# A change to a kernel

A Trainium2 kernel in Tile. Each change is traced through the code before it is run; then its result is given, and at the end why.

## The inputs

From the reference program:

~~~python
D_MODEL = 1024
BATCH = 1
SEQ = 1024
DEPTH = 2
N_MIXERS = 2
N_POOL_LAYERS = (DEPTH + 1) // 2
N_GDN_LAYERS = DEPTH // 2
PLE_DIM = 256
D_FF = 4 * D_MODEL
POOL_WINDOWS = (2, 4, 8, 16)
N_POOL_GROUPS = len(POOL_WINDOWS)
POOL_GROUP = D_MODEL // N_POOL_GROUPS
GDN_HEADS = 8
GDN_HEAD_DIM = 128
GDN_KEY_DIM = GDN_HEADS * GDN_HEAD_DIM
GDN_VAL_DIM = GDN_HEADS * GDN_HEAD_DIM
GDN_CONV_DIM = 2 * GDN_KEY_DIM + GDN_VAL_DIM
GDN_IN_DIM = GDN_CONV_DIM + GDN_VAL_DIM + 2 * GDN_HEADS
CONV_WIDTH = 4
CHUNK = 64
DEEPNORM_ALPHA = (2.0 * DEPTH) ** 0.25
DEEPNORM_BETA = (8.0 * DEPTH) ** -0.25
LN_EPS = 1e-5
RMS_EPS = 1e-6
L2_EPS = 1e-6
kernel_name = "pool_gdn_deepnorm_hybrid"
_drawn_inputs = setup_inputs
def setup_inputs(seed: int = 0) -> dict:
    key = jax.random.key(seed)
    ks = jax.random.split(key, 20)
    f32 = jnp.float32
    nrm = lambda k, s: jax.random.normal(k, s, f32)
    dt = jnp.exp(jax.random.uniform(ks[9], (N_GDN_LAYERS, GDN_HEADS), f32,
                                    math.log(1e-3), math.log(1e-1)))
    return {
        "x": nrm(ks[0], (BATCH, SEQ, D_MODEL)),
        "p": nrm(ks[1], (DEPTH, BATCH, SEQ, PLE_DIM)),
        "ln_gain": 1.0 + 0.02 * nrm(ks[2], (DEPTH, 2, D_MODEL)),
        "ln_bias": 0.02 * nrm(ks[3], (DEPTH, 2, D_MODEL)),
        "pool_w": nrm(ks[4], (N_POOL_LAYERS, N_POOL_GROUPS, POOL_GROUP, POOL_GROUP)) * (POOL_GROUP ** -0.5) * DEEPNORM_BETA,
        "pool_b": 0.02 * nrm(ks[5], (N_POOL_LAYERS, N_POOL_GROUPS, POOL_GROUP)),
        "pool_scale": 1.0 + 0.1 * nrm(ks[6], (N_POOL_LAYERS, D_MODEL)),
        "gdn_w_in": nrm(ks[7], (N_GDN_LAYERS, D_MODEL, GDN_IN_DIM)) * (D_MODEL ** -0.5),
        "gdn_conv": nrm(ks[8], (N_GDN_LAYERS, CONV_WIDTH, GDN_CONV_DIM)) * (CONV_WIDTH ** -0.5),
        "gdn_a_log": jnp.log(jax.random.uniform(ks[10], (N_GDN_LAYERS, GDN_HEADS), f32, 1.0, 16.0)),
        "gdn_dt_bias": dt + jnp.log(-jnp.expm1(-dt)),
        "gdn_norm_w": 1.0 + 0.02 * nrm(ks[11], (N_GDN_LAYERS, GDN_HEAD_DIM)),
        "gdn_w_out": nrm(ks[12], (N_GDN_LAYERS, GDN_VAL_DIM, D_MODEL)) * (GDN_VAL_DIM ** -0.5) * DEEPNORM_BETA,
        "mlp_w1": nrm(ks[13], (DEPTH, D_MODEL, D_FF)) * (D_MODEL ** -0.5),
        "mlp_w2": nrm(ks[14], (DEPTH, D_FF, D_MODEL)) * (D_FF ** -0.5) * DEEPNORM_BETA,
        "ple_gate_w": nrm(ks[15], (DEPTH, D_MODEL, D_MODEL)) * (D_MODEL ** -0.5),
        "ple_gate_b": 0.02 * nrm(ks[16], (DEPTH, D_MODEL)),
        "ple_proj": nrm(ks[17], (DEPTH, PLE_DIM, D_MODEL)) * (PLE_DIM ** -0.5),
    }
def setup_inputs(seed=0):
    import zlib
    import numpy as np
    out = dict(_drawn_inputs(seed))
    spreads = {}
    factors = {'pool_b': 3.969, 'gdn_a_log': 2.749, 'gdn_norm_w': 8.0, 'ple_gate_b': 8.0}
    for name, (base, spread) in spreads.items():
        noise = np.random.default_rng([zlib.crc32(name.encode()), seed]).standard_normal(out[name].shape)
        drawn = base * np.exp(spread * noise) if base else spread * noise
        out[name] = __import__('jax').numpy.asarray(drawn.astype(out[name].dtype))
    for name, factor in factors.items():
        out[name] = (out[name] * factor).astype(out[name].dtype)
    return out
~~~

## The kernel

This version passes the check below. Parts that the changes do not touch are left out, as marked.

~~~python
from contextlib import ExitStack
import concourse.bass as bass
import concourse.tile as tile
from concourse import mybir
from concourse._compat import with_exitstack
F32 = mybir.dt.float32
F32R = mybir.dt.float32r
BF16 = mybir.dt.bfloat16
I32 = mybir.dt.int32
AF = mybir.ActivationFunctionType
ALU = mybir.AluOpType
AX = mybir.AxisListType
P = 128
S = 1024
D = 1024
H = 8
WINDOWS = (2, 4, 8, 16)
# ... lines 18 to 26 left out
def trunk(ctx: ExitStack, tc: tile.TileContext, io: dict):
    nc = tc.nc
    V, A, G, T = nc.vector, nc.scalar, nc.gpsimd, nc.tensor
    const = ctx.enter_context(tc.tile_pool(name="const", bufs=1))
    big = ctx.enter_context(tc.tile_pool(name="big", bufs=10))
    wsm = ctx.enter_context(tc.tile_pool(name="wsm", bufs=2))
    rawp = ctx.enter_context(tc.tile_pool(name="rawp", bufs=3))
    tmp = ctx.enter_context(tc.tile_pool(name="tmp", bufs=6))
    psum = ctx.enter_context(tc.tile_pool(name="psum", bufs=8, space=bass.MemoryType.PSUM))
    dram = ctx.enter_context(tc.tile_pool(name="dram", bufs=1, space=bass.MemoryType.DRAM))
    uid = [0]
    def nm(s):
        uid[0] += 1
        return f"{s}_{uid[0]}"
    def new_big(dt, s):
        return big.tile([P, 4096], dt, tag="big", name=nm(s))
    def new_ps():
        return psum.tile([P, 512], F32, tag="ps", name=nm("ps"))
    def new_tmp(dt=F32, s="tmp"):
        return tmp.tile([P, 512], dt, tag="tmp", name=nm(s))
    def new_raw():
        return rawp.tile([P, 1024], F32, tag="raw", name=nm("raw"))
    h4 = lambda ap: ap.rearrange("p (h c) -> p h c", h=4)
    ps4 = lambda: h4(new_ps())
    def split(hi, lo, src):
        A.copy(hi, src)
        V.tensor_tensor(lo, src, hi.bitcast(F32), ALU.subtract)
    def mm3(ps, lh, ll, rh, rl, first, last, more=False):
        T.matmul(ps, lh, rh, start=first, stop=False, skip_group_check=more)
        T.matmul(ps, lh, rl, start=False, stop=False, skip_group_check=more)
        T.matmul(ps, ll, rh, start=False, stop=last, skip_group_check=more)
    def load_wsm(src, pool=None):
        raw = new_raw()
        nc.sync.dma_start(raw, src)
        wh, wl = ((pool or wsm).tile([P, 8, P], F32R, tag="raw" if pool else s, name=nm(s)) for s in ("wh", "wl"))
        split(wh, wl, raw.rearrange("p (k c) -> p k c", k=8))
        return wh, wl
    def load_ba():
        raw = new_raw().rearrange("p (k c) -> p k c", k=8)
# ... lines 66 to 78 left out
        for _ in range(3):
# ... lines 80 to 82 left out
    def new_stats():
        st = const.tile([P, 8, 16], F32, tag="lnsm", name=nm("lnsm"), bufs=2)
# ... lines 85 to 89 left out
        A.activation(junk, y, AF.Square, bias=nmu, accum_out=ss)
# ... lines 91 to 100 left out
        for _ in range(1 if root else 3):
# ... lines 102 to 110 left out
    def transpose_split(y, x, t):
        xh, xl, o = x[0][t // 4], x[1][t // 4], (t % 4) * P
# ... lines 113 to 131 left out
    def fetch_w(src, nh, kk):
        raw = new_raw().rearrange("p (k c) -> p k c", k=2)
# ... lines 134 to 139 left out
        for kk in range(4):
# ... lines 141 to 143 left out
    def gate_logits(x, wk, gb, t, nh):
        xh, xl, o = x[0][t // 4], x[1][t // 4], (t % 4) * P
# ... lines 146 to 153 left out
        ps = new_ps()
# ... lines 155 to 159 left out
    def embed0():
        pT, ple = (new_big(F32R, s).rearrange("p (z k c) -> p z k c", z=2, k=2) for s in ("pT", "ple"))
        def load(dst, src, c):
            raw = new_raw().rearrange("p (k c) -> p k c", k=2)
            nc.sync.dma_start(raw, src[:, c].rearrange("(k p) c -> p k c", p=P))
            split(dst[:, 0, :, c], dst[:, 1, :, c], raw)
# ... lines 166 to 170 left out
    def embed1(pool):
        w, nxt = {}, {}
        def load_w(nh):
            w[nh] = [pool.tile([P, 2, 512], F32R, tag=s, name=nm(s)) for s in ("plh", "pll")]
            raw = new_raw().rearrange("p (k c) -> p k c", k=2)
            nc.sync.dma_start(raw, io["ple"][1][:, cols(nh)].rearrange("(k p) c -> p k c", p=P))
            split(*w[nh], raw)
        def load_p(t, nh):
            raw = new_tmp(F32, "praw").rearrange("p (z k c) -> p z k c", z=2, k=2)
# ... lines 180 to 199 left out
    def gate(i, x, acc, wk, gb, early, pending):
        xh, xl = x
        done = dict(early)
# ... lines 203 to 214 left out
        two = lambda t: t.rearrange("p (k c) -> p k c", k=2)
        sub = lambda o, a, b: V.tensor_tensor(o, a, b, ALU.subtract)
        add = lambda o, a, b: V.tensor_tensor(o, a, b, ALU.add)
        ra, rb = {}, {}
        def new_t():
            t = new_big(F32R, "xt").rearrange("p (z k c) -> p z k c", z=2, k=4)
            return t[:, 0], t[:, 1]
        def cut(t, r):
            for e in range(2):
                split(t[0][:, 2 * e:2 * e + 2, :], t[1][:, 2 * e:2 * e + 2, :], r[e])
        def make_t1():
            for e in range(2):
                r = ra[e] = two(wsm.tile([P, 1024], F32, tag="wh", name=nm("ra")))
# ... lines 228 to 231 left out
        def make_t2():
            for e in range(2):
                r = rb[e] = two(wsm.tile([P, 1024], F32, tag="wl", name=nm("rb")))
                sub(r, f(b22h, e), ra[e])
                add(r, r, f(b22l, e))
            cut(t2, rb)
        def make_t3():
            for e in range(2):
                r = ra[e] = two(wsm.tile([P, 1024], F32, tag="wh", name=nm("ra")))
                sub(r, rb[e], f(b11h, e))
                sub(r, r, f(b11l, e))
        def make_t4():
            for e in range(2):
                sub(rb[e], f(b21h, e), rb[e])
                add(rb[e], rb[e], f(b21l, e))
        t1, t2 = new_t(), new_t()
        make_t1()
        between = {4: make_t2, 5: make_t3, 6: make_t4}
        for t in (4, 5, 6, 7, 0, 1, 2, 3):
            s = gate_logits(x, wk, gb, t, 1)
            gate_apply(i, acc, s, t, 1)
            if t in between:
                between[t]()
            if t == 0:
                t4 = b12h, b12l
# ... lines 257 to 263 stand in the diff
        add = lambda o, a, b: V.tensor_tensor(o, a, b, ALU.add)
        with tc.tile_pool(name=f"mlp{i}", bufs=5) as q:
            new_h = lambda s: q.tile([P, 2, 512], F32, tag="q", name=nm(s))
            place = {P5: 0, P1: 1, P2: 2, P4: 3, P6: 4, P7: 5, P3: 6}
            st = {}
            n_op = [0]
            def prep_a(p, k):
                if p not in st:
                    w = []
                    for f in range(2):
                        r = new_raw()
                        nc.sync.dma_start(r, io["w1"][i, 2 * p + f])
                        r = r.rearrange("p (k c) -> p k c", k=8)
                        w += [r[:, 0:4, :], r[:, 4:8, :]]
                    st[p] = dict(w=w, op={}, ps={}, h={})
                d = st[p]
                a11, a12, a21, a22 = d["w"]
                if k == P1:
                    src = a11
                elif k == P2:
                    src = a12
                elif k == P6:
                    add(a21, a21, a22)
                    sub(a11, a21, a11)
                    src = a11
                elif k == P5:
                    src = a21
                elif k == P7:
                    src = new_tmp(F32, "s3").rearrange("p (k c) -> p k c", k=4)
                    sub(src, a22, a11)
                elif k == P4:
                    src = a22
                else:
                    sub(a12, a12, a11)
                    src = a12
                o = wsm.tile([P, 2, 4, P], F32R, tag=("wl", "wh")[n_op[0] % 2], name=nm("wo"))
# ... lines 300 to 302 left out
            def multiply_a(p, k):
                d = st[p]
                o, ps, h = d["op"].pop(k), d["ps"], d["h"]
                bank = {P1: 0, P6: 0, P7: 0, P4: 0, P2: 1, P5: 2, P3: 2}[k]
                new = k in (P1, P2, P5)
# ... lines 308 to 334 left out
                elif k == P3:
# ... lines 336 to 338 left out
                    s2, s3, s4 = d23[:, 0], d23[:, 1], d4[:, 0]
# ... lines 340 to 351 left out
            def load_w2(n):
# ... lines 353 to 355 left out
                src = io["w2"][i].rearrange("(g f p) c -> f p g c", f=2, p=P)
# ... lines 357 to 405 left out
            chain = {}
            where = {P1: (0, 0, 0), P2: (0, 0, 1), P5: (1, 1, 0), P6: (0, 1, 0), P7: (1, 1, 1), P4: (1, 0, 1), P3: (0, 1, 1)}
            def take(k, tt):
                th, nh, last = where[k]
# ... lines 410 to 415 left out
            bank = {P1: 0, P6: 0, P7: 0, P4: 0, P2: 1, P5: 2, P3: 2}
            def multiply_b(k, gs, tt):
                new = k in (P1, P2, P5)
# ... lines 419 to 421 left out
                for g in gs:
                    lh, ll, rh, rl = ops[k, g]
                    for j in range(2):
                        mm3(chain[bank[k], tt], lh[:, j, o], ll[:, j, o], rh[:, j, :], rl[j],
                            new and g == 0 and j == 0, g == 7 and j == 1, not new)
                if gs[-1] == 7:
                    take(k, tt)
            def norm(t):
                layer_norm(acc(t), stats(t), g2, b2, True, None if out is None else out[t * P:(t + 1) * P, :])
            seq = [(k, g) for k in (P1, P5, P6, P7, P4, P2, P3) for g in range(8)]
            order = []
            for p in range(17):
                order += [(p, P1), (p - 1, P4), (p, P2), (p - 1, P3), (p, P6), (p, P5), (p, P7)]
            order = [o for o in order if 0 <= o[0] < 16]
            for n in range(3):
                prep_a(*order[n])
            cut_t3()
            for n, o in enumerate(order):
                if n + 3 < len(order):
                    prep_a(*order[n + 3])
                if n == len(order) - 2:
                    for c in range(4):
# ... lines 444 to 449 stand in the diff
                if (k, g) == (P2, 0):
                    gb = new_big(F32, "gb")
                    g2, b2 = gb[:, 0:D], gb[:, D:2 * D]
                    nc.sync.dma_start(g2, io["rows"][row].partition_broadcast(P))
# ... lines 454 to 459 stand in the diff
                    finish(g)
                if k == P3 and g0 <= g < 7:
                    continue
                last = (k, g) == (P3, 7)
                for tt in range(4):
                    if last and ahead and tt in (0, 3):
                        for f in ahead[tt]:
                            f()
                    multiply_b(k, range(g0, 8) if last else (g,), tt)
                    if last:
                        norm(4 + tt)
        return [lambda t=t: finish(t) for t in range(4, 8)]
    x2_d = dram.tile([S, D], F32, name="x2_d")
    sz_d = dram.tile([H, P, S], F32, name="sz_d")
# ... lines 474 to 479 stand in the diff
    h_d = [[dram.tile([7, P, 2, 512], F32, name=f"h{i}_{g}_d", tag=f"h{i}_{g}_d") for g in range(8)] for i in range(2)]
    xd_d = dram.tile([2, H, 8, 64, 64], F32, name="xd_d")
    identr = const.tile([P, P], F32R, name="identr")
    ident = identr.bitcast(F32)
    def layer0(pool):
        pload, pp = embed0()
        for f in pload[0:2]:
            f()
        stage = new_big(F32, "stage")
        praw = stage[:, 0:2048].rearrange("p (g k c) -> p g k c", g=4, k=2)
        for g in range(2):
            nc.sync.dma_start(praw[:, 2 * g:2 * g + 2], io["pool_w"][2 * g:2 * g + 2].rearrange("g (k p) c -> p g k c", p=P))
        psc = load_bc(pool, ROW_POOL_S)
        nxt = load_wsm(io["xTt"][0])
        braw = stage[:, 2048:3584]
        nc.sync.dma_start(braw, io["band"].rearrange("p a c -> p (a c)"))
        craw = stage[:, 3584:3840].rearrange("p (a c) -> p a c", a=2)
        nc.sync.dma_start(craw, io["cmats"][:, 0:7:6, :])
        pbr = pool.tile([P, D], F32, tag="bc", name="pbr")
        G.memset(pbr, 0.0)
        nc.sync.dma_start(pbr[0:1, :], io["rows"][ROW_POOL_B:ROW_POOL_B + 1, :])
        nc.sync.dma_start(pbr[32:33, :], io["rows"][ROW_POOL_B:ROW_POOL_B + 1, :])
# ... lines 502 to 515 left out
        acc = new_acc()
# ... lines 517 to 524 left out
        for step in range(11):
            if step == 1:
                g1, b1 = load_bc(pool, 0), load_bc(pool, 4)
# ... lines 528 to 549 left out
            if t < 8:
                xh, xl = nxt
# ... lines 552 to 572 left out
            if step == 3:
                wk = new_wk()
                load_w_half(wk, io["gate"][0], 0)
                gb = load_bc(pool, ROW_GATE_B)
            t = step - 3
            if 0 <= t < 8:
                if t % 4 == 0:
                    for z, s in zip(x1, ("xh", "xl")):
                        z.append(new_big(F32R, s).rearrange("p (k c) -> p k c", k=8))
                transpose_split(acc(t), x1, t)
            t = step - 5
            if 0 <= t < 4:
                early.append((t, gate_logits(x1, wk, gb, t, 0)))
        return *gate(0, x1, acc, wk, gb, early, []), acc
    with tc.tile_pool(name="l0", bufs=4) as pool:
        r1, cut_t3, acc = layer0(pool)
    x2 = new_xT()
    def finish(t, acc=acc):
        nc.sync.dma_start(x2_d[t * P:(t + 1) * P, :], acc(t))
        transpose_split(acc(t), x2, t)
    first = {}
    def load_first(key, pool):
# ... lines 595 to 608 stand in the diff
        cr = pool.tile([P, 5, P], F32R, name="cr")
        V.tensor_copy(cr, raw)
        um, lm, ones, _, fold = (cr[:, a].bitcast(F32) for a in range(5))
        lmr = cr[:, 1]
        cw = pool.tile([P, 24, 4], F32, name="cw")
        nc.sync.dma_start(cw, io["conv"])
        nw = pool.tile([P, 1], F32, name="nw")
        nc.sync.dma_start(nw, io["norm_w"])
        hr = pool.tile([P, 2, 64], F32, name="hr")
        nc.sync.dma_start(hr, io["hrow"].partition_broadcast(P))
        halo = pool.tile([P, 24, 3], F32, name="halo")
        ba = pool.tile([P, S], F32, tag="u", name="ba")
        for s in ("beta", "ea", "g", "gl", "kn", "rk", "rt", "qn"):
            g[s] = sm(pool, s)
        for s in ("vs", "ca", "rs", "rs2"):
            g[s] = sm(gd, s)
        ghr = sm(pool, "gh", F32R)
        esuf = ex[:, 1, :]
        v3 = lambda t: t.rearrange("p (n h) -> p n h", n=8)
        def gates():
            pst = new_ps().rearrange("p (n c) -> p n c", n=8)
# ... lines 630 to 639 left out
            V.tensor_scalar(s1, e, 2.0, None, ALU.add)
# ... lines 641 to 644 left out
            for c in (15, 13, 11, 9, 7, 5, 3):
                V.scalar_tensor_tensor(q, q, 1.0 / c, s2, ALU.add, ALU.mult)
            V.scalar_tensor_tensor(q, q, 1.0, s1, ALU.add, ALU.mult)
            V.tensor_scalar(z, z, 0.0, None, ALU.max)
            V.scalar_tensor_tensor(z, q, 2.0, z, ALU.mult, ALU.add)
            V.scalar_tensor_tensor(g["g"], ea, -1.0, z, ALU.mult, ALU.mult)
            V.tensor_copy(ghr, g["g"])
            V.tensor_tensor(g["gl"], g["g"], ghr.bitcast(F32), ALU.subtract)
            V.tensor_scalar(beta, beta, 1.0, None, ALU.add)
            V.reciprocal(beta, beta)
        def sums():
            psx = new_ps()[:, 0:192].rearrange("p (a c) -> p a c", a=3)
# ... lines 657 to 662 stand in the diff
            rh, rl = new_tmp(F32R, "dh"), new_tmp(F32R, "dl")
            c = n * 8 + gi * 4
            m4 = um.unsqueeze(1).broadcast_to([P, 4, P])
            V.tensor_tensor(h4(rh), m4, bc4(ghr.bitcast(F32)[:, c:c + 4]), ALU.mult)
            V.tensor_tensor(h4(rl), m4, bc4(g["gl"][:, c:c + 4]), ALU.mult)
            masked[gi, n] = rh, rl
        def decay(gi, n):
            rh, rl = masked.pop((gi, n))
            ps = new_ps()
            T.matmul(ps, lmr, rh, start=True, stop=False)
            T.matmul(ps, lmr, rl, start=False, stop=True)
            e = new_tmp(F32, "e")
            A.activation(e, ps, AF.Exp)
            G.affine_select(h4(dec[gi][:, n, :]), h4(e), [[0, 4], [1, P]], base=0, channel_multiplier=-1,
                            compare_op=ALU.is_ge, fill=0.0)
            nc.sync.dma_start(dt_d[n, gi], dec[gi][:, n, :])
        def norm2(tiles, out, h, half):
            ps = ps4()
            for j in range(4):
                T.transpose(ps[:, j, :], chunk(tiles, half * 4 + j, h), ident)
            s = h4(new_tmp())
            if out is g["kn"]:
                A.activation(s, ps, AF.Square)
                kt = h4(new_tmp(F32, "kt"))
                A.copy(kt, ps)
                nc.sync.dma_start(kt_d[half * 4:half * 4 + 4, :, h, :].rearrange("n p c -> p n c"), kt)
                V.tensor_reduce(v3(out)[:, half * 4:half * 4 + 4, h], s, AX.X, ALU.add)
                return
            for j in range(4):
                c = (half * 4 + j) * 8 + h
                A.activation(s[:, j, :], ps[:, j, :], AF.Square, accum_out=out[:, c:c + 1])
# ... lines 694 to 702 left out
        def couple(h, half):
            ps = ps4()
            at = h4(new_tmp(F32, "at"))
# ... lines 706 to 717 left out
            nc.sync.dma_start(a21_d[h, ns].rearrange("n i j -> i n j"), at[0:64, :, 64:128])
        lanes = {}
        def lanes_load():
            L = new_big(F32, "L").rearrange("p (i j) -> p i j", i=64)
            nc.sync.dma_start(L, ad_d.rearrange("b h n i j -> (b h n) i j"))
            lanes["L"] = L
        def substitute(m):
            L = lanes["L"]
            u = pool.tile([P, 1024], F32, tag="u", name=nm("u"))
            w = 63 - m
            parts, o = [], 0
            for a, b in ((0, m // 2), (m // 2, m)):
                if b > a:
                    n = (b - a) * w
                    parts.append((a, b, u[:, o:o + n].rearrange("p (i j) -> p i j", j=w)))
                    o += n
            for a, b, v in parts:
                shape = [P, b - a, w]
                V.tensor_tensor(v, L[:, a:b, m:m + 1].broadcast_to(shape), L[:, m:m + 1, m + 1:64].broadcast_to(shape), ALU.mult)
            for a, b, v in parts:
                V.tensor_tensor(L[:, a:b, m + 1:64], L[:, a:b, m + 1:64], v, ALU.add)
        def lanes_store():
# ... lines 740 to 751 stand in the diff
            rsqrt(rs, qn, g["rt"])
# ... lines 753 to 765 stand in the diff
                G.memset(xin[:, 0:3], 0.0)
            A.copy(xin[:, 3:515], ps)
            A.activation(y, ps, AF.Copy, scale=cw[:, j, 3:4])
            if not hf:
# ... lines 770 to 776 stand in the diff
            A.activation(sg, sg, AF.Copy, scale=nw[:, 0:1])
# ... lines 778 to 787 stand in the diff
        for u, f in zip((0, 1, 1, 2), left):
            at(u, f)
        at(3, gates)
        at(5, sums)
        todo = [(gi, n) for gi in range(2) for n in range(8)]
        for k, (gi, n) in enumerate(todo):
# ... lines 794 to 800 stand in the diff
            at(u, scales, h0, h1)
# ... lines 802 to 826 stand in the diff
        fin = None
        for u, (s, h, hf) in enumerate(units):
            wh, wl = weights(u)
            weights(u + 1)
            ps = new_ps()
            for k in range(8):
                if s == "ba":
                    T.matmul(ps, wh[k // 4][:, k % 4, :], xh[hf][:, k, :], start=k == 0, stop=False)
                    T.matmul(ps, wh[k // 4][:, k % 4, :], xl[hf][:, k, :], start=False, stop=k == 7)
                else:
                    mm3(ps, wh[:, k, :], wl[:, k, :], xh[hf][:, k, :], xl[hf][:, k, :], k == 0, k == 7)
            fin = None
            if s == "ba":
                A.copy(ba[:, cols(hf)], ps)
            elif s == "z":
                z_out(h, hf, ps)
            else:
                fin = conv_a(s, h, jof[s] + h, hf, ps)
            for f in side.get(u, []):
# ... lines 846 to 860 stand in the diff
                szt = wsm.tile([P, 8, P], F32, tag="wl", name=nm("szt"))
            else:
                first = new_big(F32, "first").rearrange("p (a h c) -> p a h c", a=4, h=8)
                X, szt = first[:, 0], first[:, 1]
            G.memset(X[64:128, :, 0:64], 0.0)
            nc.sync.dma_start(X[0:64, :, 0:64], xd_d[0, :, n].rearrange("h i j -> i h j"))
            nc.sync.dma_start(X[64:128, :, 64:128], xd_d[1, :, n].rearrange("h i j -> i h j"))
            nc.sync.dma_start(X[0:64, :, 64:128], a21_d[:, n].rearrange("h i j -> i h j"))
            t11 = gd.tile([64, 8, 64], F32, tag="t11", name=nm("t11"), bufs=2)
            nc.sync.dma_start(t11, t_d[:, n].rearrange("h i j -> i h j"))
            nc.sync.dma_start(szt, sz_d[:, :, n * P:(n + 1) * P].rearrange("h d t -> d h t"))
            dt = new_raw().rearrange("p (g c) -> p g c", g=2)
            nc.sync.dma_start(dt, dt_d[n].rearrange("g p c -> p g c"))
            dts = [h4(dt[:, gi, :]) for gi in range(2)]
            ctr = new_big(F32, "ctr").rearrange("p (a h c) -> p a h c", a=8, h=4)
            if n < 7:
                nc.sync.dma_start(ctr[:, 0:2].rearrange("p a h c -> p (a h c)"), kt_d[n].rearrange("p h c -> p (h c)"))
            pre[n] = dict(X=X, szt=szt, t11=t11, dt=dts, c=ctr)
        def merge_a(n):
            d = pre[n]
            pw = new_ps().rearrange("p (h c) -> p h c", h=8)
            for h in range(8):
                T.matmul(pw[64:128, h, :], d["X"][0:64, h, 64:128], d["t11"][:, h, :], start=True, stop=True)
            d["wt"] = new_tmp(F32, "wt").rearrange("p (h c) -> p h c", h=8)
            A.copy(d["wt"][64:128], pw[64:128])
        def merge_b(n):
            d = pre[n]
            px = new_ps().rearrange("p (h c) -> p h c", h=8)
            for h in range(8):
                T.matmul(px[0:64, h, :], d["wt"][64:128, h, :], d["X"][64:128, h, 64:128], start=True, stop=True)
            A.copy(d["X"][0:64, :, 64:128], px[0:64])
        def kq(n, gi):
            d = pre[n]
            pq = ps4()
            for j, h in enumerate(groups[gi][1]):
# ... lines 896 to 952 left out
        def norm(n):
# ... lines 954 to 957 left out
            for gi in range(2):
                for j in range(4):
                    A.activation(junk[:, 0:P], d["c"][:, 6 + gi, j], AF.Square, accum_out=ss[:, gi * 4 + j:gi * 4 + j + 1])
            c = slice(n * 8, n * 8 + 8)
            V.tensor_tensor(ms, ss, g["rs2"][:, c], ALU.mult)
            V.tensor_scalar(ms, ms, RMS_EPS, None, ALU.add)
            rsqrt(r, ms, t)
            V.tensor_tensor(r, r, g["rs"][:, c], ALU.mult)
        def turn(n, gi):
            d = pre[n]
            o = d["c"][:, 6 + gi]
            for j in range(4):
                c = 16 + gi * 4 + j
                A.activation(o[:, j], o[:, j], AF.Copy, scale=d["f"][:, c:c + 1])
            if gi == 0 and n % 4 == 0:
                oT.append(new_big(F32, "oT").rearrange("p (h c) -> p h c", h=8))
            pt = ps4()
            for j in range(4):
                T.transpose(pt[:, j, :], d["c"][:, 6 + gi, j], ident)
            V.tensor_tensor(oT[n // 4][:, g4(gi), (n % 4) * P:(n % 4 + 1) * P], pt, d["szt"][:, g4(gi), :], ALU.mult)
        def both(f, n):
            if 0 <= n < 8:
                f(n, 0)
                f(n, 1)
        late = {}
        def prepare():
            both(kq, 0)
            merge_a(0)
            both(kv, 0)
            merge_b(0)
# ... lines 988 to 993 stand in the diff
            def w_step(n, z):
                nonlocal wk
                kk = {(4, 2): 0, (5, 0): 1, (5, 2): 2, (6, 0): 3, (6, 1): 4}.get((n, z))
                if kk is None:
                    return
                if kk == 0:
                    wk = new_wk()
                else:
                    split_w(wk, kk - 1, raw.pop(kk - 1))
                if kk < 4:
# ... lines 1004 to 1009 stand in the diff
                    load(n + 1)
                    merge_a(n + 1)
                if n == 7:
                    fill.pop(0)()
                both(solve, n)
                w_step(n, 0)
                both(kq, n + 1)
                if 2 <= n < 5:
                    pp.pop(0)()
                both(state_out, n)
                if n == 7:
                    fill.pop(0)()
# ... lines 1022 to 1027 left out
                norm(n)
                if n == 6:
                    for t in range(8):
                        nc.sync.dma_start(acc(t), x2_d[t * P:(t + 1) * P, :])
                w_step(n, 2)
                if n == 5:
                    acc = new_acc()
                    fill = [lambda t=t: mix_out(oT, wk, acc, stats, t, 0) for t in range(8)]
            for k, f in enumerate(fill):
                if k == 4:
                    both(turn, 7)
                f()
# ... lines 1040 to 1046 stand in the diff
        else:
            oh = wsm.tile([P, 8, P], F32R, tag="wh", name=nm("oh"))
            ol = wsm.tile([P, 8, P], F32R, tag="wl", name=nm("ol"))
        split(oh, ol, oT[t // 4][:, :, (t % 4) * P:(t % 4 + 1) * P])
        ps = new_ps()
        for k in range(8):
            mm3(ps, oh[:, k, :], ol[:, k, :], wk[0][:, k, :], wk[1][:, k, :], k == 0, k == 7)
# ... lines 1054 to 1064 stand in the diff
    with tc.tile_pool(name="l1", bufs=4) as pool:
        g1, b1 = load_bc(pool, 2), load_bc(pool, 6)
        x3 = new_xT()
        left = []
        load_w_half(wk, io["w_out"], 1)
        for t in range(8):
            mix_out(oT, wk, acc, stats, t, 1)
            layer_norm(acc(t), stats(t), g1, b1, True)
            left.append(lambda t=t: transpose_split(acc(t), x3, t))
            if len(left) > 3:
                left.pop(0)()
        gb = load_bc(pool, ROW_GATE_B + 1)
        load_w_half(wk, io["gate"][1], 0)
        r1, cut_t3 = gate(1, x3, acc, wk, gb, [], left)
    mlp(1, r1, cut_t3, acc, 3, out=io["out"])
def _layout(i):
# ... lines 1081 to 1084 left out
    x = i["x"].reshape(S, D)
# ... lines 1086 to 1093 left out
    ba = np.zeros((D, P), f)
# ... lines 1095 to 1113 left out
    two = np.zeros((P, P))
    two[0], two[32] = 1.0, 1.0
# ... lines 1116 to 1120 left out
    first = [np.where((d >= 0) & (d < w), 1.0 / np.minimum(k[None, :] + 1.0, w), 0.0) - eye for w in WINDOWS]
    a["band"] = np.stack(cur + prev + first, axis=1).astype(f)
    return {n: np.ascontiguousarray(v) for n, v in a.items()}
def kernel(**inputs):
# ... lines 1125 to 1129 left out
    io = {n: nc.dram_tensor(f"in_{n}", a.shape, F32, kind="ExternalInput").ap() for n, a in arrays.items()}
    io["out"] = nc.dram_tensor("out_0_dram", (S, D), F32, kind="ExternalOutput").ap()
# ... lines 1132 to 1135 left out
~~~

## The check

Each version is built for the chip and then run in the instruction-level simulator with its race detector on. The run must end, and the outputs must be finite and agree with the reference within bounds. A version can fail by a data race, a semaphore race, a deadlock, NaN or inf, wrong values, a read of memory that it has not written, or a refusal by the build. The simulator fills memory that was never written with NaN and refuses most reads of bytes that still belong to an earlier tile. Tile gives a tile its slot at its first write; tiles of one tag take their slots in the order in which the code first writes them, while other ready work may be reordered; a deadlock over slots is found when the kernel is built.

## Change 1, to the kernel above

~~~diff
--- before.py
+++ after.py
@@ -257,7 +257,8 @@
                 cut(t4, rb)
         t3 = new_t()
         return [(b11h, b11l), (b21h, b21l), t2, t1, t3, t4, (b22h, b22l)], lambda: cut(t3, ra)
-    def mlp(i, r1, cut_t3, acc, row, finish=None, ahead=None, out=None):
+    def mlp(i, r1, cut_t3, acc, row, finish=None, ahead=None, out=None, side=()):
+        side = list(side)
         P1, P2, P6, P5, P7, P4, P3 = range(7)
         stats = new_stats()
         sub = lambda o, a, b: V.tensor_tensor(o, a, b, ALU.subtract)
@@ -444,6 +445,8 @@
                         load_w2(c)
                     prep_b(*seq[0])
                 multiply_a(*o)
+                if side and 4 <= n < 108 and n * 64 // 112 != (n - 1) * 64 // 112:
+                    side.pop(0)()
             for n, (k, g) in enumerate(seq):
                 if n % 2 == 0 and 4 + n // 2 < 16:
                     load_w2(4 + n // 2)
@@ -454,6 +457,8 @@
                     nc.sync.dma_start(b2, io["rows"][row + 4].partition_broadcast(P))
                 if n + 1 < len(seq):
                     prep_b(*seq[n + 1])
+                if side and n >= 8:
+                    side.pop(0)()
                 if k == P2 and g % 2:
                     norm(g // 2)
                 if k == P3 and g < 4 and finish:
@@ -474,6 +479,39 @@
     dt_d = dram.tile([8, 2, P, 512], F32, name="dt_d")
     pp_d = dram.tile([2, 2, 8, P, 512], F32, name="pp_d")
     kt_d = dram.tile([8, P, H, P], F32, name="kt_d")
+    kqv_d = dram.tile([8, P, 3, H, P], F32, name="kqv_d")
+    jof = {"ba": 32, "K": 8, "Q": 0, "z": 24, "V": 16}
+    pairs = [("Q", 0), ("V", 0), ("z", 2), ("Q", 2), ("V", 2), ("z", 4), ("Q", 4), ("V", 4), ("Q", 6), ("V", 6), ("z", 6)]
+    ws_d = [dram.tile([7, P, 2, 512], F32, name=f"ws{p}_d", tag=f"ws{p}_d") for p in range(len(pairs))]
+    def pair_parts(p):
+        j = jof[pairs[p][0]] + pairs[p][1]
+        t = {}
+        add = lambda o, a, b: V.tensor_tensor(o, a, b, ALU.add)
+        def load(key, f, z):
+            t[key] = new_tmp(F32, key)
+            nc.sync.dma_start(t[key], io["w_in"][j + f][:, 4 * z:4 * z + 4, :].rearrange("p k c -> p (k c)"))
+        def cut(k, src=None):
+            hi, lo = new_tmp(F32R, "hi"), t.pop("lo") if src is None else new_tmp(F32R, "lo")
+            src = lo.bitcast(F32) if src is None else src
+            split(hi, lo, src)
+            nc.sync.dma_start(ws_d[p][k][:, 0], hi.bitcast(F32))
+            nc.sync.dma_start(ws_d[p][k][:, 1], lo.bitcast(F32))
+        def s3():
+            t["lo"] = new_tmp(F32R, "lo")
+            add(t["lo"].bitcast(F32), t["a1"], t["b1"])
+            cut(4)
+        def s_of(k, o, a):
+            add(t[o], t[o], t[a])
+            cut(k, t[o])
+        return [lambda: (load("a1", 0, 0), load("b1", 1, 0)),
+                lambda: (load("b2", 1, 1), cut(0, t["a1"])),
+                s3,
+                lambda: cut(5, t["b2"]),
+                lambda: (s_of(3, "b1", "b2"), load("a2", 0, 1)),
+                lambda: s_of(2, "a1", "b1"),
+                lambda: cut(1, t["a2"]),
+                lambda: s_of(6, "a2", "a1")]
+    parts = [f for p in range(len(pairs)) for f in pair_parts(p)]
     ad_d = dram.tile([2, H, 8, 64, 64], F32, name="ad_d")
     a21_d = dram.tile([H, 8, 64, 64], F32, name="a21_d")
     t_d = dram.tile([H, 8, 64, 64], F32, name="t_d")
@@ -595,14 +633,14 @@
         first[key] = load_ba() if key[0] == "ba" else load_wsm(io["w_in"][8 + key[1]], pool)
     ahead = {0: [lambda: load_first(("ba", 0), None), lambda: load_first(("K", 0), rawp)],
              3: [lambda: load_first(("K", 1), None)]}
-    left = mlp(0, r1, cut_t3, acc, 1, finish, ahead)
+    left = mlp(0, r1, cut_t3, acc, 1, finish, ahead, side=parts)
     def sm(pool, s, dt=F32):
         return pool.tile([P, 64], dt, tag=s, name=nm(s))
     def bc4(ap):
         return ap.unsqueeze(2).broadcast_to([P, 4, P])
     def chunk(tiles, n, h):
         return tiles[n // 4][:, h, (n % 4) * P:(n % 4 + 1) * P]
-    def project(gd, pool, x2, left, first, heads, g, ex, ahead):
+    def project(gd, pool, x2, left, first, g, ex, ahead, load0):
         xh, xl = x2
         raw = new_raw().rearrange("p (a c) -> p a c", a=8)[:, 0:5, :]
         nc.sync.dma_start(raw, io["cmats"][:, 1:6, :])
@@ -657,6 +695,7 @@
             for a, m in enumerate((um, lm, ones)):
                 T.matmul(psx[:, a, :], m, g["g"], start=True, stop=True)
             A.activation(ex, psx, AF.Exp)
+        K = [new_big(F32, "K").rearrange("p (h c) -> p h c", h=8) for _ in range(2)]
         dec = [new_big(F32, "dec").rearrange("p (n c) -> p n c", n=8) for _ in range(2)]
         masked = {}
         def decay_rhs(gi, n):
@@ -740,12 +779,11 @@
             L = lanes["L"]
             V.memset(L.rearrange("p i j -> p (i j)")[:, 0:4096:65], 1.0)
             nc.sync.dma_start(xd_d.rearrange("b h n i j -> (b h n) i j"), L)
-            lanes["Lt"] = new_big(F32, "Lt").rearrange("p (i j) -> p i j", i=64)
         def lanes_turn(q):
-            L, lt, c = lanes["L"], lanes["Lt"], slice(q * 8, q * 8 + 8)
-            A.copy(lt[0:64, c], L[0:64].rearrange("p i j -> p j i")[:, c])
-            if q == 7:
-                nc.sync.dma_start(t_d.rearrange("h n i j -> (h n) i j"), lt[0:64])
+            L, c = lanes["L"], slice(q * 8, q * 8 + 8)
+            lt = new_tmp(F32, "lt")[0:64].rearrange("p (i j) -> p i j", i=8)
+            A.copy(lt, L[0:64].rearrange("p i j -> p j i")[:, c])
+            nc.sync.dma_start(t_d.rearrange("h n i j -> (h n) i j")[:, c], lt)
         def q_scales():
             qn, rs, rs2 = g["qn"], g["rs"], g["rs2"]
             V.tensor_scalar(qn, qn, L2_EPS, None, ALU.add)
@@ -753,13 +791,9 @@
             V.tensor_scalar(rs, rs, 128.0 ** -0.5, None, ALU.mult)
             V.tensor_tensor(rs2, rs, rs, ALU.mult)
             V.tensor_scalar(rs2, rs2, 1.0 / 128.0, None, ALU.mult)
-        def head_tile(s, hf):
-            if (s, hf) not in heads:
-                heads[s, hf] = new_big(F32, s).rearrange("p (h c) -> p h c", h=8)
-            return heads[s, hf]
         def conv_a(s, h, j, hf, ps):
             xin = pool.tile([P, 516], F32, tag="xin", name=nm("xin"), bufs=2)
-            y = head_tile(s, hf)[:, h, :]
+            y = K[hf][:, h, :]
             if hf:
                 G.tensor_copy(xin[:, 0:3], halo[:, j, :])
             else:
@@ -770,7 +804,114 @@
                 G.tensor_copy(halo[:, j, :], xin[:, 512:515])
             for c in (2, 1, 0):
                 V.scalar_tensor_tensor(y, xin[:, c:c + 512], cw[:, j, c:c + 1], y, ALU.mult, ALU.add)
-            return lambda: A.activation(y, y, AF.Silu)
+            def fin():
+                A.activation(y, y, AF.Silu)
+                nc.sync.dma_start(kqv_d[hf * 4:hf * 4 + 4, :, 0, h, :].rearrange("n p c -> p n c"),
+                                  y.rearrange("p (n c) -> p n c", n=4))
+            return fin
+        def by_pairs(pool, ts, b):
+            P1, P2, P6, P5, P7, P4, P3 = range(7)
+            right = {P1: b[1, 1], P2: b[2, 1], P6: ts[2], P5: ts[1], P7: ts[3], P4: ts[4], P3: b[2, 2]}
+            slots = (("wl", wsm), ("wh", wsm), ("raw", rawp), ("wl", wsm), ("wh", wsm), ("raw", rawp), ("raw", rawp))
+            st, todo = {}, {}
+            bank_of = {P1: 0, P6: 0, P7: 0, P4: 0, P2: 1, P5: 2, P3: 2}
+            def later(n, f, *a):
+                todo.setdefault(n, []).append(lambda: f(*a))
+            def prep(n):
+                p, k = order[n]
+                tag, pl_ = slots[n % 7]
+                o = pl_.tile([P, 2, 4, P], F32R, tag=tag, name=nm("wp"))
+                nc.sync.dma_start(o.bitcast(F32).rearrange("p z k c -> p (z k c)"), ws_d[p][k].rearrange("p z c -> p (z c)"))
+                st.setdefault(p, dict(op={}, ps={}))["op"][k] = o
+            def head(s, h, x, y, n):
+                if s == "z":
+                    A.activation(y, x, AF.Silu)
+                    A.activation(y, y, AF.Copy, scale=nw[:, 0:1])
+                    nc.sync.dma_start(sz_d[h], y)
+                    return
+                j = jof[s] + h
+                A.activation(y, x, AF.Copy, scale=cw[:, j, 3:4])
+                for c in (2, 1, 0):
+                    d = 3 - c
+                    V.scalar_tensor_tensor(y[:, d:S], x[:, 0:S - d], cw[:, j, c:c + 1], y[:, d:S], ALU.mult, ALU.add)
+                later(n + 1, done, s, h, y, n + 1)
+            def done(s, h, y, n):
+                A.activation(y, y, AF.Silu)
+                y8 = y.rearrange("p (n c) -> p n c", n=8)
+                nc.sync.dma_start(kqv_d[:, :, 1 if s == "Q" else 2, h, :].rearrange("n p c -> p n c"), y8)
+                if s == "Q":
+                    for half in range(2):
+                        later(n + 1 + half, norm_q, y8, h, half)
+            def norm_q(y8, h, half):
+                ps = ps4()
+                for j in range(4):
+                    T.transpose(ps[:, j, :], y8[:, half * 4 + j, :], ident)
+                q = h4(new_tmp())
+                for j in range(4):
+                    c = (half * 4 + j) * 8 + h
+                    A.activation(q[:, j, :], ps[:, j, :], AF.Square, accum_out=g["qn"][:, c:c + 1])
+            def multiply(n):
+                p, k = order[n]
+                d = st[p]
+                s, h = pairs[p]
+                o, bank = d["op"].pop(k), bank_of[k]
+                new = k in (P1, P2, P5)
+                if new:
+                    d["ps"][bank] = new_ps()
+                ps = d["ps"][bank]
+                for kk in range(4):
+                    mm3(ps, o[:, 0, kk, :], o[:, 1, kk, :], right[k][0][:, kk, :], right[k][1][:, kk, :],
+                        new and kk == 0, kk == 3, not new)
+                if k == P1:
+                    d["x"] = new_big(F32, "xy").rearrange("p (a c) -> p a c", a=4)
+                x = d["x"]
+                x11, x12, x21, x22 = x[:, 0, 0:512], x[:, 0, 512:S], x[:, 1, 0:512], x[:, 1, 512:S]
+                if k == P1:
+                    A.copy(x11, ps)
+                elif k == P2:
+                    V.tensor_tensor(x11, ps, x11, ALU.add)
+                elif k == P6:
+                    A.copy(x12, ps)
+                elif k == P7:
+                    A.copy(x22, ps)
+                    V.scalar_tensor_tensor(x22, d["ps"][2], -1.0, x22, ALU.mult, ALU.subtract)
+                elif k == P4:
+                    A.activation(x21, ps, AF.Copy, scale=-1.0)
+                    later(n + 1, head, s, h + 1, x[:, 1], x[:, 3], n + 1)
+                elif k == P3:
+                    V.tensor_tensor(x12, ps, x12, ALU.add)
+                    later(n + 1, head, s, h, x[:, 0], x[:, 2], n + 1)
+                    del st[p]
+            order = []
+            for p in range(len(pairs) + 1):
+                order += [(p, P1), (p - 1, P4), (p, P2), (p - 1, P3), (p, P6), (p, P5), (p, P7)]
+            order = [o for o in order if 0 <= o[0] < len(pairs)]
+            m, room = 62, 0.0
+            steps = {}
+            last = len(order) - 9
+            for n, (p, k) in enumerate(order[:last]):
+                room += 2.72 - (0.4 if pairs[p][0] == "z" else 1.45)
+                while n > 2 and m > 0 and (room > 0 or n == last - 1):
+                    steps.setdefault(n, []).append(m)
+                    room -= 0.4 + 2.1e-3 * m * (63 - m)
+                    m -= 1
+            for q in range(8):
+                later(last + 1 + q // 2, lanes_turn, q)
+            later(last, lanes_store)
+            for n in range(5):
+                prep(n)
+            for n in range(len(order) + 4):
+                if n + 5 < len(order):
+                    prep(n + 5)
+                if n < len(order):
+                    multiply(n)
+                for f in todo.pop(n, []):
+                    f()
+                for m in steps.get(n, []):
+                    substitute(m)
+                if n == len(order) - 3:
+                    load0()
+            assert not todo
         def z_out(h, hf, ps):
             sg = new_tmp()
             A.activation(sg, ps, AF.Silu)
@@ -778,10 +919,7 @@
             nc.sync.dma_start(sz_d[h, :, cols(hf)], sg)
         units = [("ba", 0, 0), ("K", 0, 0), ("K", 1, 0), ("ba", 0, 1), ("K", 0, 1), ("K", 1, 1)]
         units += [("K", h, hf) for h in range(2, 8) for hf in range(2)]
-        units += [("Q", h, hf) for h in range(8) for hf in range(2)]
-        units += [("z", h, hf) for h in range(8) for hf in range(2)]
-        units += [("V", h, hf) for hf in range(2) for h in range(8)]
-        jof = {"ba": 32, "K": 8, "Q": 0, "z": 24, "V": 16}
+        units += [("z", h, hf) for h in range(2) for hf in range(2)]
         side = {}
         def at(u, f, *a):
             side.setdefault(u, []).append(lambda: f(*a))
@@ -794,7 +932,6 @@
             u = (5, 6, 8, 10, 11, 13, 15, 16)[k // 2]
             at(u, decay_rhs, gi, n)
             at(u + 1, decay, gi, n)
-        K = [head_tile("K", 0), head_tile("K", 1)]
         for k, (h, hf) in enumerate([(0, 0), (1, 0), (0, 1), (1, 1)] + [(h, hf) for h in range(2, 8) for hf in range(2)]):
             at(4 + k, norm2, K, g["kn"], h, hf)
         for h0, h1, u in ((0, 4, 11), (4, 6, 15), (6, 8, 19)):
@@ -802,25 +939,48 @@
         for k, u in enumerate((12, 12, 13, 13, 14, 14, 15, 15, 16, 17, 16, 18, 19, 19, 19, 19)):
             at(u, couple, k // 2, k % 2)
         at(20, lanes_load)
-        m, room = 62, 0.0
-        for u in range(22, 58):
-            room += 2.2 if u < 34 else 4.2 if u < 50 else 1.5
-            while m > 0 and (room > 0 or u == 57):
-                at(u, substitute, m)
-                room -= 0.4 + 2.1e-3 * m * (63 - m)
-                m -= 1
-        at(58, lanes_store)
-        for q in range(8):
-            at(58 + q // 2, lanes_turn, q)
-        for k in range(16):
-            at(36 + k, lambda k=k: norm2([heads["Q", 0], heads["Q", 1]], g["qn"], k // 2, k % 2))
-        for u, f in ahead:
-            at(u, f)
+        r1, r2, ts = None, {}, {}
+        b = {(r, c): (xh[c - 1][:, 4 * r - 4:4 * r, :], xl[c - 1][:, 4 * r - 4:4 * r, :]) for r in (1, 2) for c in (1, 2)}
+        two = lambda z, e: z[:, 2 * e:2 * e + 2, :]
+        part = lambda z, e: two(z, e).bitcast(F32)
+        pl = lambda o, a, b_: V.tensor_tensor(o, a, b_, ALU.add)
+        mi = lambda o, a, b_: V.tensor_tensor(o, a, b_, ALU.subtract)
+        def new_r(t):
+            return t.rearrange("p (k c) -> p k c", k=2)
+        def neg_mi(o, a, bb, e):
+            V.scalar_tensor_tensor(o, a, -1.0, part(bb[0], e), ALU.mult, ALU.subtract)
+            mi(o, o, part(bb[1], e))
+        def cut(k, e, r):
+            split(two(ts[k][0], e), two(ts[k][1], e), r)
+        def new_t(*ks):
+            for k in ks:
+                t = new_big(F32R, "t").rearrange("p (z k c) -> p z k c", z=2, k=4)
+                ts[k] = t[:, 0], t[:, 1]
+        def right_a(e):
+            r = new_r(pool.tile([P, 1024], F32, tag="u", name=nm("r")))
+            mi(r, part(b[1, 1][0], e), part(b[1, 2][0], e))
+            pl(r, r, part(b[1, 1][1], e))
+            mi(r, r, part(b[1, 2][1], e))
+            cut(1, e, r)
+            r2[e] = new_r(new_raw())
+            neg_mi(r2[e], r, b[2, 2], e)
+            cut(2, e, r2[e])
+        def right_b(e):
+            r = new_r(pool.tile([P, 1024], F32, tag="u", name=nm("r")))
+            neg_mi(r, r2[e], b[1, 1], e)
+            cut(3, e, r)
+            neg_mi(r2[e], r2[e], b[2, 1], e)
+        at(8, new_t, 1, 2)
+        for u, f_, e in ((9, right_a, 0), (11, right_a, 1), (18, right_b, 0), (19, right_b, 1)):
+            at(u, f_, e)
+        at(17, new_t, 3)
+        for u, f_ in ahead:
+            at(u, f_)
         w = dict(first)
         def weights(k):
             if k < len(units):
                 s, h, hf = units[k]
-                key = (s, h) if s != "V" else (s, h, hf)
+                key = (s, h)
                 if key not in w:
                     w[key] = load_ba() if s == "ba" else load_wsm(io["w_in"][jof[s] + h])
                 return w[key]
@@ -846,15 +1006,25 @@
                 f()
             if fin:
                 fin()
+        for e in range(2):
+            split(two(b[1, 2][0], e), two(b[1, 2][1], e), r2[e])
+        ts[4] = b[1, 2]
+        by_pairs(pool, ts, b)
         q_scales()
-    def chain(gd, heads, g, ex):
-        hc = lambda s, n, h: heads[s, n // 4][:, h, n % 4 * P:(n % 4 + 1) * P]
+    def chain(gd, g, ex):
+        kqv = {}
+        hc = lambda s, n, h: kqv[n][:, "KQV".index(s), h, :]
         eg, esuf, etot = ex[:, 0, :], ex[:, 1, :], ex[:, 2, :]
         oT = []
         pre = {}
         St = None
         groups = ((0, range(0, 4)), (1, range(4, 8)))
         g4 = lambda gi: slice(gi * 4, gi * 4 + 4)
+        def load_kqv(n):
+            if n < 8:
+                t = kqv[n] = new_big(F32, "kqv")[:, 0:3072].rearrange("p (a h c) -> p a h c", a=3, h=8)
+                for a in (slice(0, 2), slice(2, 3)):
+                    nc.sync.dma_start(t[:, a].rearrange("p a h c -> p (a h c)"), kqv_d[n][:, a].rearrange("p a h c -> p (a h c)"))
         def load(n):
             if n:
                 X = wsm.tile([P, 8, P], F32, tag="wh", name=nm("X"))
@@ -988,6 +1158,7 @@
         def run(pool, stats):
             nonlocal St
             St = pool.tile([P, 8, P], F32, tag="S", name="St")
+            load_kqv(1)
             fill = []
             pp = embed1(pool)
             wk, raw = None, {}
@@ -1004,6 +1175,7 @@
                     raw[kk] = fetch_w(io["w_out"], 0, kk)
             for n in range(8):
                 both(state_in, n)
+                load_kqv(n + 2)
                 if n:
                     pp.pop(0)()
                 if n < 7:
@@ -1040,7 +1212,10 @@
                 if pp:
                     pp.pop(0)()
             return oT, wk, acc
-        return lambda: load(0), prepare, run
+        def load0():
+            load_kqv(0)
+            load(0)
+        return load0, prepare, run
     def mix_out(oT, wk, acc, stats, t, nh):
         if nh == 0 and t in (1, 3):
             oh, ol = (rawp.tile([P, 8, P], F32R, tag="raw", name=nm(s)) for s in ("oh", "ol"))
@@ -1054,11 +1229,12 @@
         a = acc(t)[:, cols(nh)]
         V.scalar_tensor_tensor(a, a, ALPHA, ps, ALU.mult, ALU.add, accum_out=stats(t)[:, nh:nh + 1])
     with tc.tile_pool(name="gd", bufs=1) as gd:
-        heads, g = {}, {}
+        g = {}
         ex = gd.tile([P, 3, 64], F32, name="ex")
-        load0, prepare, run = chain(gd, heads, g, ex)
+        load0, prepare, run = chain(gd, g, ex)
         with tc.tile_pool(name="gdp", bufs=1) as pool:
-            project(gd, pool, x2, left, first, heads, g, ex, [(64, load0), (65, prepare)])
+            project(gd, pool, x2, left, first, g, ex, [], load0)
+            prepare()
         with tc.tile_pool(name="gdc", bufs=1) as pool:
             stats = new_stats()
             oT, wk, acc = run(pool, stats)
~~~

### Trace

1. The diff, hunk by hunk.
 - `mlp`: gains `side`, with pops in both loops.
 - New DRAM: `kqv_d`, `ws_d`. `pair_parts` makes 8 callbacks for each of 11 pairs on tag "tmp" (6 slots).
 - `mlp(0, ...)` gets `side=parts`; `project` takes `load0` and loses `heads`.
 - K becomes two plain "big" tiles, allocated before `dec`.
 - `lanes_turn`: the "big" tile `Lt` becomes eight "tmp" tiles stored to slices of `t_d`.
 - `conv_a`: K only, stores to `kqv_d`.
 - `by_pairs`: seven products for two heads, tags wl/wh/raw/big/ps/tmp.
 - Units: Q, V and z for heads 2-7 leave; `right_a`/`right_b` form operands in `u`, `raw` and `big`.
 - `chain`: reads K, Q, V through `load_kqv`; `load0` now issues `load_kqv(0)` and `load(0)`.

2. Are all 88 callbacks popped? The first loop pops where `n * 64 // 112` changes for n = 4..107: 61 - 1 = 60. The second pops one per n from 8, so the other 28 end at n = 35 of 56. All `ws_d` writes come before `project`.

3. Tmp slots in `pair_parts`. Part 1 holds a1, b1, b2, hi, lo: five. Part 4 holds a1, b1, b2, hi, lo, and then a2 follows: six at most. b2 is last read in that part's add, before the load of a2, so nothing waits on a later allocation here. The tmp use of the unseen `multiply_a` and `prep_b` lines is left out and cannot be counted.

4. Algebra of the left operands. k=0 is a1; k=1 is a2; k=3 is b1+b2; k=2 is a1+b1+b2; k=4 is a1+b1 from `s3`, before b1 changes; k=5 is b2; k=6 is a2+a1+b1+b2. These match the numbering P1..P3 = 0..6.

5. Right operands. `right_a` gives ts1 = B11-B12 and ts2 = -(B11-B12)-B22. `right_b` gives ts3 = -ts2-B11 = B22-B12 and ts4 = -ts2-B21. Bank 0 after P6 plus bank 2 (P5+P3) gives x12 = C12. x22 is `-bank2 - x22` at P7, when bank 2 holds only P5, because P3 of that pair comes in the next round. x21 is minus bank 0 after P4. x11 is P1+P2. The signs close. ts4 overwrites B12 only after the unit loop, and no product in `right` reads B12.

6. Rotation of weight tiles. `slots` over seven gives wl at 0,3; wh at 1,4; raw at 2,5,6. With `prep(n + 5)` before `multiply(n)`, six consecutive tiles are live, within 2/2/3 slots. `r2[0]` and `r2[1]` hold two raw slots from units 9 and 11, leaving one for `load_wsm`. They are read for the last time by the splits before `by_pairs`. No cycle.

7. Big slots in the units. x2 takes 4, K 2, dec 2, ts1 and ts2 2: ten. ts3 is first written at unit 18. The couples of heads 0-3 are placed at units 12-15 and those of heads 4-7 at 16-19; if they read the matching `dec` (body left out), `dec[0]` is free by then. L at 20 follows the last couple at 19, when `dec[1]` is free too.

8. Big slots in `by_pairs`. x2 4, ts 3 and L leave two for "xy" once K is free. Pair 0 has P3 at n=8, head at 9, done at 10, and `norm_q` at 11 and 12. P1 of pair 2 is at n=12 and needs a third xy, while `norm_q` half 1 of pair 0, emitted after it, still reads the first. Is that a deadlock? The only readers outstanding are `T.transpose` instructions into a PSUM tile. They need neither the blocked copy nor its big slot, and about four of eight banks are held. Other ready work may be reordered, so the transposes run and free the slot.

9. Length of `order`: p=0 keeps 5 entries, p=1..10 keep 7 each, p=11 keeps (10,P4) and (10,P3). Total 5+70+2 = 77. `last` = 68: `lanes_store` at 68, `lanes_turn` at 69..72, so `t_d` and `xd_d` are written by n=72.

10. Where is `load0` called? `if n == len(order) - 3:` is n=74, at the end of that trip. It issues `load_kqv(0)` and `load(0)`. Are all their sources written before it?
 - `kqv_d`, pair 9 ("V", 6): P4 at n=69 gives done at 71, P3 at n=71 gives done at 73. Both stores precede 74. The last Q pair is earlier. K was stored in the units. This closes.
 - `sz_d`: `load` contains `nc.sync.dma_start(szt, sz_d[:, :, n * P:(n + 1) * P].rearrange("h d t -> d h t"))`, which reads all eight heads.

11. Who writes `sz_d[6]` and `sz_d[7]`? The reduced units write only z heads 0 and 1 through `z_out`. Pairs ("z", 2) and ("z", 4) write 2-5. Heads 6 and 7 come only from the last pair, index 10, ("z", 6). Its entries are P1 at 68, P2 at 70, P6 at 72, P5 at 73, P7 at 74, P4 at 75, P3 at 76. `later(n + 1, head, s, h + 1, ...)` from P4 runs at n=76 and stores `sz_d[7]`; the one from P3 runs at n=77 and stores `sz_d[6]`. The loop runs to n=80, so both are emitted, but after the load at n=74.

12. Can reordering rescue the read? Dependencies are tracked in program order: at the load, heads 6 and 7 have no earlier writer, so the later stores become writes after a read and are kept behind it. It is therefore not a race either. The load covers tokens 0..127 of both heads, in DRAM that nothing has written. `szt` is not reloaded: `pre[0]` keeps it, `prepare` does not call `load(0)` in its printed lines, and `turn(0, 1)` multiplies `d["szt"][:, g4(1), :]` into `oT`. The bytes are consumed, on every schedule.

13. Remaining places. `load(1)` and later are issued in `run`, after `project`, when all heads are stored. `load_kqv(n + 2)` is also later than every store. In `lanes_turn`, `t_d...[:, c]` slices the i dimension, eight rows at a time, matching `lt` as (i=8, j=64). In `pair_parts`, `io["w_in"][j + f][:, 4 * z:4 * z + 4, :]` needs a three-dimensional head layout; the `_layout` lines are left out and it is not judged.

14. Weighing. Slot pressure at step 8 closes by the reorderable transposes, and the product algebra closes. The load of `sz_d` at n=74, before the stores of heads 7 and 6 at n=76 and 77, is certain. The first wrong event is a read of never-written memory; NaN in the rows of the first 128 tokens would be its consequence. The forecast is failure by that unwritten read, with NaN downstream as the nearest alternative description.

Verdict before the run: it reads memory that it has not written, or goes out of bounds (chance of passing: 4 in 100).

### Result

The version produced NaN or inf.

~~~text
NonfiniteError: sz_d_76 has 32768 nan elements, 25%
~~~

## Trying a fix

Steps 10 to 12 found it: `sz_d_76` is read with 32768 of 8 x 128 x 128 elements NaN, two heads of eight. The load at n=74 must follow the head callback at n=77, since any last pair stores that late; moving the call keeps `pairs` intact.

~~~diff
--- before.py
+++ after.py
@@ -910,5 +910,5 @@
                 for m in steps.get(n, []):
                     substitute(m)
-                if n == len(order) - 3:
+                if n == len(order):
                     load0()
             assert not todo
~~~

At n=77 the callback for z head 6 is popped before `load0()`; head 7 stored at n=76 and the V stores ended at n=73, so every source has its writer. The loop runs to n=80, so the call still happens. Between the old and new place no big or raw tile is allocated, so slot order stays. The remaining risk is a fault in `run` or in the values that the NaN stop hid. Chance of passing: 84 in 100.

The patched version passed the check.

The pass confirms that all eight heads of `sz_d` now have their stores traced before the load and that the NaN stop hid no second fault that this check reports; the patched version was not run on a chip. It cures the fault and keeps the whole change. The patch moves more than it had to: the sources of `load_kqv(0)` and the other sources of `load(0)` had all their stores traced by n=74, and their loads now come three trips later in program order, though only the `szt` load had to move.

## Why change 1 failed

The rule comes from the code and from the check: a load is tied only to writes traced before it, and the simulator fills memory that was never written with NaN. In the kernel before the change, units 34 to 49 held z and `load0` was at unit 64, after all of them. A chip would be harmed too: `turn` would multiply heads 6 and 7 of the first 128 tokens by whatever DRAM held (not run).

The trace in hindsight. The forecast of failure and of its place was right; the verdict named the kind as a read of unwritten memory, whereas the check reported NaN or inf, which step 14 had put second. Steps 9 to 12 hold and decided it. Step 7 rested on the left-out body of `couple`. Step 3 left the tmp use of `multiply_a` uncounted, and step 13 left the layout of `io["w_in"]` unjudged. The patched version keeps the pair schedule, the slot rotation and the eight-part `t_d` stores. Its pass settles, within the check, the doubts about the tmp slots at step 3, the big slots at step 7, deadlock at step 8, the signs at step 5 and the layout at step 13. The trace named no second fault, and none showed.

To carry over. When a change moves the producers of a DRAM scratch tensor into a software-pipelined loop with delayed callbacks, compute the trip of each slice's last store and compare it with the trip at which a prefetch of all slices is issued. Here the prefetch was safe for Q, K and V but two trips early for z head 7 and three for z head 6.
